# A change to a kernel

A Trainium2 kernel in raw Bass. Each change is traced through the code before it is run; then its result is given, and at the end why.

## The inputs

From the reference program:

~~~python
D_MODEL = 1024
BATCH = 1
SEQ = 256
DEPTH = 2
N_HEADS = 16
HEAD_DIM = D_MODEL // N_HEADS
N_KV_HEADS = 4
GROUP = N_HEADS // N_KV_HEADS
ROT_DIM = HEAD_DIM // 4
ROPE_THETA = 500000.0
WINDOW = 128
BLOCK = 128
CONV_WIDTH = D_MODEL
CONV_K = 3
D_FF = -(-8 * D_MODEL // (3 * 256)) * 256
Q_W = N_HEADS * HEAD_DIM
KV_W = N_KV_HEADS * HEAD_DIM
IN_COLS = Q_W + 2 * KV_W + 3 * CONV_WIDTH + 2 * D_MODEL
RMS_EPS = 1e-6
NEG_INF = -1e30
CHUNK = 64
N_A_LAYERS = DEPTH // 2
N_B_LAYERS = DEPTH - N_A_LAYERS
EPS = 1e-6
MA_HEADS = 8
MA_QK = 64
MA_V = D_MODEL // MA_HEADS
MA_CONV = 4
MA_QK_COLS = 2 * MA_HEADS * MA_QK
MA_PROJ = MA_QK_COLS + 2 * D_MODEL + 2 * MA_HEADS
SB_HEADS = 16
SB_DIM = D_MODEL // SB_HEADS
SB_BLOCK = 128
PEER_HEADS = 8
PEER_NKEYS = 128
PEER_EXPERTS = PEER_NKEYS * PEER_NKEYS
PEER_QDIM = 256
PEER_TOPK = 16
PEER_BLOCK = 128
_drawn_inputs = setup_inputs
def setup_inputs(seed=0):
    out = dict(first_inputs(seed))
    for name, value in second_inputs(seed + 1).items():
        if name != "x":
            out[name + "_2"] = value
    return out
def setup_inputs(seed=0):
    import zlib
    import numpy as np
    out = dict(_drawn_inputs(seed))
    spreads = {}
    factors = {'attn_sink': 8.0,
     'ada_b_2': 8.0,
     'norm_mix_g_2': 8.0,
     'norm_ffn_g_2': 8.0,
     'ma_hnorm_g_2': 8.0,
     'kv_ada_b_2': 8.0,
     'kv_norm_g_2': 8.0,
     'k_norm_g_2': 8.0,
     'sb_q_norm_g_2': 8.0}
    for name, (base, spread) in spreads.items():
        noise = np.random.default_rng([zlib.crc32(name.encode()), seed]).standard_normal(out[name].shape)
        drawn = base * np.exp(spread * noise) if base else spread * noise
        out[name] = __import__('jax').numpy.asarray(drawn.astype(out[name].dtype))
    for name, factor in factors.items():
        out[name] = (out[name] * factor).astype(out[name].dtype)
    return out
~~~

## The kernel

This version passes the check below. Parts that the changes do not touch are left out, as marked.

~~~python
import math
from contextlib import ExitStack
import numpy as np
import concourse.bass as bass
from concourse import mybir
F32 = mybir.dt.float32
F32R = mybir.dt.float32r
I32 = mybir.dt.int32
U32 = mybir.dt.uint32
ALU = mybir.AluOpType
ACT = mybir.ActivationFunctionType
AX = mybir.AxisListType
P = 128
D = 1024
SEQ = 256
NT = SEQ // P
KC = D // P
DEPTH = 2
# ... lines 19 to 25 left out
FC = D_FF // P
EPS = 1e-6
NEG = -1e30
R = 4
# ... lines 30 to 32 left out
CONVP_S, ATTNP_S, OUT_S, FFN_S, DOWN_S = 13, 15, 17, 19, 30
# ... lines 34 to 38 left out
D_UNITS = 4 + 4 + 4 + 4 + 4 + FC
A_UNITS = 4 + 2 + 4 + 6 + 4 + 4 + 4 + 4
G_PRE, G_FFN, CONVW = 0, KC, 2 * KC
NCOL = 2 * KC + 3 * KC
LSTM_HEADS, LSTM_QK, LSTM_V, LSTM_CONV = 8, 64, 128, 4
SB_HEADS, SB_DIM = 16, 64
PEER_HEADS, NKEYS, TOPK = 8, 128, 16
EXPERTS = NKEYS * NKEYS
ADA_CHUNKS = 2 * 6 * KC + 2 * KC
ADA_LAYER = ADA_CHUNKS // DEPTH
KV_ADA = 2 * 6 * KC
PICKS = PEER_HEADS * TOPK
RING = 8
HALF_RING = RING // 2
PART = 2
DIAGS = 8
CORE = 4
CHOICES = [[(0, 0, 2), (0, 2, 8)], [(0, 0, 8)], [(1, 0, 8)], [(1, 0, 8)]]
CHOICES_BEFORE = [0, 2, 3, 4, 5]
def counted(first, steps):
    out = []
    for name, n in steps:
# ... lines 61 to 72 stand in the diff
    return [(("core", i), CORE) for i in range(len(STICK_GROUPS[t]) + 2)]
def plan_of(t):
    out, q, step = ((3, 3, 4), (2, 2, 3))[t]
# ... lines 76 to 82 stand in the diff
N_MIX, N_FFN, N_KV, LCONV = 0, 2 * KC, 4 * KC, 5 * KC
NCOL2 = 5 * KC + LSTM_CONV * KC
# ... lines 85 to 95 stand in the diff
def build(nc, ins, out):
    ctx = ExitStack()
    with ctx:
        def sem(name):
            return ctx.enter_context(nc.semaphore(name))
# ... lines 101 to 110 left out
        hT = sb("hT", [P, KC, SEQ])
        wring = sb("wring", [P, R, KC, COLS])
        adac = sb("adac", [P, ADA_CHUNKS])
        adal = sb("adal", [P, ADA_LAYER])
        cols2 = sb("cols2", [P, NCOL2])
        adab = sb("adab", [P, ADA_CHUNKS])
        rsb = sb("rsb", [P, 32])
        modA = sb("modA", [P, 5, KC])
# ... lines 119 to 168 left out
        grows = sb("grows", [P, 3, D])
# ... lines 170 to 205 left out
        eidx = se("eidx", [P, NT, PICKS], I32)
# ... lines 207 to 209 left out
        gel = se("gel", [P, PICKS])
        ring_a = wring[:, R2:R].rearrange("p r k n -> p (r k n)").rearrange("p (r d) -> p r d", d=2 * D)
        ring_b = se("ring_b", [P, HALF_RING, 2 * D])
# ... lines 213 to 219 stand in the diff
        early.close()
        qpt = cand[:, :, :].rearrange("p h (a n) -> p (h a) n", a=2)
        def sk(name, shape, dt=F32):
            return sb(name, shape, dt)
        after = sk("after", [P, P])
# ... lines 225 to 235 left out
        pd = [psum("pd0"), psum("pd1")]
# ... lines 237 to 239 left out
        w_in_slot = [sem(f"w_in_slot{i}") for i in range(R)]
        w_free = sem("w_free")
# ... lines 242 to 244 left out
        cols_free, gain_free = sem("cols_free"), [sem("gain_free0"), sem("gain_free1")]
        pd_full, pd_free = sem("pd_full"), sem("pd_free")
        pa_full, pa_free = sem("pa_full"), sem("pa_free")
# ... lines 248 to 254 stand in the diff
        nm_ready, p_ready = sem("nm_ready"), sem("p_ready")
        pt_full, pt_ready = sem("pt_full"), sem("pt_ready")
        o_full, o_read = sem("o_full"), sem("o_read")
# ... lines 258 to 267 left out
        f_ready = sem("f_ready")
        whi_ready, wlo_ready = sem("whi_ready"), sem("wlo_ready")
        even_half_used, down_half_used = sem("even_half_used"), sem("down_half_used")
# ... lines 271 to 276 stand in the diff
        v_ready = sem("v_ready")
        qk_pre, qk_silu = sem("qk_pre"), sem("qk_silu")
        if_full, if_abs, if_log, if_sum, if_exp = sem("if_full"), sem("if_abs"), sem("if_log"), sem("if_sum"), sem("if_exp")
# ... lines 280 to 288 left out
        qp_ready, sc_ready, chosen = sem("qp_ready"), sem("sc_ready"), sem("chosen")
        g_arg, g_exp = sem("g_arg"), sem("g_exp")
        rows_free, wait_seen = sem("rows_free"), sem("wait_seen")
# ... lines 292 to 295 left out
        row_in = [sem(f"row_in{i}") for i in range(RING)]
# ... lines 297 to 312 left out
        def _(sp):
            for t in range(NT):
                sp.dma_start(x[:, t, :], ins["x"][0, t * P:(t + 1) * P, :]).then_inc(x_in, 16)
            sp.dma_start(ident[:, :], ins["c_ident"]).then_inc(ident_in, 16)
            def load(l, i, parts):
                sp.wait_ge(w_free, l * SLOTS_A + i + 1)
                for dst, src in parts:
                    sp.dma_start(dst, src).then_inc(w_in_slot[i % R], 16)
            def cut(w, l, c0, n, k0=0, k=KC):
                v = w[bass.ds(l, 1), k0 * P:(k0 + k) * P, c0:c0 + n]
                return v.rearrange("a (k p) n -> p (a k) n", p=P)
            def params(l):
                sp.wait_ge(cols_free, l + 1)
                sp.dma_start(cols[:, :], ins["cols_a"][bass.ds(l, 1)].rearrange("a p n -> p (a n)")).then_inc(cols_in, 16)
                sp.dma_start(sinks[:, :], ins["attn_sink"][bass.ds(l, 1), :].partition_broadcast(P).rearrange("p a h -> p (a h)")).then_inc(cols_in, 16)
            def gain(l, n):
                sp.wait_ge(gain_free[n], l + 1)
                sp.dma_start(post_gain[:, n, :], ins[("g_post_mix", "g_post_ffn")[n]][bass.ds(l, 1), :]
                             .partition_broadcast(P).rearrange("p a h -> p (a h)")).then_inc(gain_in[n], 16)
# ... lines 332 to 337 stand in the diff
                        params(l)
                    if i == 4:
                        for n in range(2):
                            gain(l, n)
                    if i < CONVP_S:
                        parts = [(slot(i), cut(ins["w_in"], l, i * COLS, COLS))]
                    elif i < FFN_S:
                        w, s0 = {0: ("w_conv_proj", CONVP_S), 1: ("w_attn_proj", ATTNP_S), 2: ("w_out", OUT_S)}[(i - CONVP_S) // 2]
                        parts = [(slot(i), cut(ins[w], l, (i - s0) * COLS, COLS))]
                    elif i < DOWN_S:
                        c0 = (i - FFN_S) * 256
                        parts = [(slot(i)[:, :, 0:256], cut(ins["w_gate"], l, c0, 256)),
                                 (slot(i)[:, :, 256:512], cut(ins["w_up"], l, c0, 256))]
                    else:
                        h, (k0, k) = (i - DOWN_S) // 3, DOWN_PIECES[(i - DOWN_S) % 3]
                        parts = [(slot(i)[:, 0:k, :], cut(ins["w_down"], l, h * COLS, COLS, k0, k))]
                    load(l, i, parts)
            def small_lstm():
                sp.wait_ge(x_ready, NT * (2 * DEPTH + 1))
                sp.dma_start(biglm[:, :], ins["c_biglm"]).then_inc(lstm_in, 16)
                sp.dma_start(wg[:, :, :], ins["ma_w_in_2"][0, :, 6 * COLS:6 * COLS + 16].rearrange("(k p) n -> p k n", p=P)).then_inc(lstm_in, 16)
                sp.dma_start(bif[:, :], ins["b_if"]).then_inc(lstm_in, 16)
                sp.dma_start(hng[:, :], ins["hnorm"]).then_inc(lstm_in, 16)
            def cols_of(name, n, l=0):
                w = ins[name]
# ... lines 363 to 373 stand in the diff
                sp.wait_ge(w_free, S2 + j + 1)
                sp.dma_start(slot(j), src).then_inc(w_in_slot[j % R], 16)
            sp.wait_ge(w_free, S2 + SLOTS_B + R)
            per_tile = (cols_of("kv_w_2", 4) + cols_of("sb_w_q_2", 2) + cols_of("sb_w_out_2", 2) + cols_of("peer_w_q_2", 4, 1))
            for m in range(NT * SLOTS_T):
                if m == R2:
                    sp.wait_ge(chosen, CHOICES_BEFORE[NT])
                    sp.dma_start(after[:, :], ins["c_after"]).then_inc(stick_in, 16)
                    sp.dma_start(tri[:, :], ins["c_tri"]).then_inc(stick_in, 16)
                    sp.dma_start(ones[:, :], ins["c_ones"]).then_inc(stick_in, 16)
                    sp.dma_start(qkg[:, 0, :], ins["k_norm_g_2"].rearrange("(a n) -> a n", a=1).partition_broadcast(P).rearrange("p a n -> p (a n)")).then_inc(stick_in, 16)
                    sp.dma_start(qkg[:, 1, :], ins["sb_q_norm_g_2"].partition_broadcast(P).rearrange("p a n -> p (a n)")).then_inc(stick_in, 16)
                    sp.dma_start(keysT[:, :, :], ins["keysT"][1]).then_inc(stick_in, 16)
                if m >= R2:
                    sp.wait_ge(w2_free, m - R2 + 1)
                sp.dma_start(wring[:, m % R2], per_tile[m % SLOTS_T]).then_inc(w2_in[m % R2], 16)
            for t in range(NT):
                sp.wait_ge(experts_done, NT + t + 1)
                sp.dma_start(out[0, t * P:(t + 1) * P, :], x[:, t, :]).then_inc(out_done, 16)
            sp.wait_ge(out_done, 16 * NT)
# ... lines 394 to 401 left out
        def _(pe):
            pe.sem_inc(w_free, R)
            pe.wait_ge(ident_in, 16)
            def transposes(u, base, src, dst_full):
                ring, full, free = base
                pe.wait_ge(free, u + 1)
                return [nc.tensor.transpose(ring[:, i * P:(i + 1) * P], src(i), ident[:, :]) for i in range(4)][-1].then_inc(full, 1)
            def weights(l, i):
                pe.wait_ge(w_in_slot[i % R], l * LANDED_LAYER[i % R] + landed(i))
            with pe.Fori(0, DEPTH) as l:
                nd, na, owed = [0], [0], [0]
                def used_up():
                    owed[0] += 1
                def mm(out_, lhsT, rhs, start, stop):
                    m = nc.tensor.matmul(out_, lhsT, rhs, start=start, stop=stop)
                    if owed[0] and not stop:
                        m.then_inc(w_free, 1)
                        owed[0] -= 1
                    return m
                def bank_d():
                    u = nd[0]
                    nd[0] += 1
                    pe.wait_ge(pd_free, l * D_UNITS + u + 1)
                    return pd[u % 2]
                def bank_a():
                    u = na[0]
                    na[0] += 1
                    pe.wait_ge(pa_free, l * A_UNITS + u + 1)
                    return pa[u % 2]
                def norm_transposes(n):
                    for t in range(NT):
                        pe.wait_ge(xn_ready, NT * (2 * l + n) + t + 1)
                        for j in range(2):
# ... lines 435 to 438 left out
                            m.then_inc(pd_full, 1)
# ... lines 440 to 455 left out
                for i in (Q_S, Q_S + 1, KV_S):
                    weights(l, i)
                    for t in range(NT):
                        if i == Q_S:
                            pe.wait_ge(hT_ready, NT * 2 * l + t + 1)
# ... lines 461 to 557 left out
                def split_row_outputs():
                    for n in range(FC, HALVES):
# ... lines 560 to 568 left out
                        for t in range(NT):
                            cut = slice(t * P, (t + 1) * P)
# ... lines 571 to 581 left out
                pe.wait_ge(hT_ready, NT * (2 * l + 2))
# ... lines 583 to 591 left out
                for i in range(FFN_S, DOWN_S):
                    banks = []
                    for half in range(2):
# ... lines 595 to 597 left out
                        for c in range(2):
# ... lines 599 to 601 left out
                            if half:
                                m.then_inc(pd_full, 1)
# ... lines 604 to 609 left out
            nd, na, owed = [DEPTH * D_UNITS], [DEPTH * A_UNITS], [0]
            def bank_d():
                u = nd[0]
                nd[0] += 1
                pe.wait_ge(pd_free, u + 1)
                return pd[u % 2]
            def bank_a():
                u = na[0]
                na[0] += 1
                pe.wait_ge(pa_free, u + 1)
                return pa[u % 2]
            def mm(out_, lhsT, rhs, start, stop):
                m = nc.tensor.matmul(out_, lhsT, rhs, start=start, stop=stop)
                if owed[0] and not stop:
                    m.then_inc(w_free, 1)
                    owed[0] -= 1
                return m
            def weights(j):
                pe.wait_ge(w_in_slot[j % R], DEPTH * LANDED_LAYER[j % R] + 16 * (j // R + 1))
# ... lines 629 to 648 left out
            def tile_columns(bank, full, src):
                for half in range(2):
                    b = bank()
                    for i in range(4):
                        c = 4 * half + i
                        m = nc.tensor.transpose(b[:, i * P:(i + 1) * P], src[:, c * P:(c + 1) * P], ident[:, :])
                    m.then_inc(full, 1)
            def gate_row(c0):
                for half in range(2):
                    b = bank_a()
                    for i in range(4):
                        c = c0 + 4 * half + i
# ... lines 661 to 676 stand in the diff
                        for k in range(KC):
# ... lines 678 to 686 stand in the diff
                row_unit(bank_d(), 7, 0, hT, pd_full, weights)
                pe.wait_ge(yT_ready, 2)
                row_unit(bank_d(), 6, 1, hT, pd_full)
                columns_of_tile(0)
                row_unit(bank_d(), 7, 1, hT, pd_full)
                pe.wait_ge(thT_ready, 1)
                queries(0, 0)
                rows_back(0)
                queries(0, 1)
                pe.wait_ge(experts_in, 32)
# ... lines 697 to 711 stand in the diff
                owed[0] = 0
                gate_row(8 * KC)
            def rows_back(t):
                for half in range(2):
                    b = bank_a()
                    for i in range(4):
                        m = nc.tensor.transpose(b[:, i * P:(i + 1) * P], hT[:, 4 * half + i, t * P:(t + 1) * P], ident[:, :])
                    m.then_inc(pa_full, 1)
            def key_bank(q, q4):
                b = bank_a()
                for i in range(4):
                    hp = 4 * q4 + i
                    m = nc.tensor.matmul(b[:, i * P:(i + 1) * P], q(hp), keysT[:, hp % 2, :], start=True, stop=True)
                m.then_inc(pa_full, 1)
            def key_scores(q):
                for q4 in range(4):
                    key_bank(q, q4)
            for t in range(NT):
# ... lines 730 to 735 stand in the diff
                col_unit(bank_d(), s // 2, s % 2, hT, pd_full)
            pe.wait_ge(lstm_in, 64)
            for g in range(2):
                for k in range(KC):
                    m = mm(pr[0][0:LSTM_HEADS, g * SEQ:(g + 1) * SEQ], wg[:, k, g * LSTM_HEADS:(g + 1) * LSTM_HEADS], hT[:, k, :],
                           k == 0, k == KC - 1)
            m.then_inc(if_full, 1)
            for j in range(2, 4):
                weights(j)
                for t in range(NT):
                    row_unit(bank_a(), j, t, hT, pa_full)
            pe.wait_ge(if_exp, 1)
            for i in range(4):
                src = (gg, gm)[i // 2]
# ... lines 750 to 774 left out
            def gate_half(h):
# ... lines 776 to 779 left out
                for k in range(KC // 2 * (h % 2), KC // 2 * (h % 2 + 1)):
                    m = mm(gate_bank[-1][:, :], hT[:, k, t * P:(t + 1) * P], slot(j)[:, k, :], k == 0, k == KC - 1)
                if not first:
                    m.then_inc(pd_full, 1)
                    owed[0] += t
            for h in range(LSTM_HEADS + 1):
                if h < LSTM_HEADS:
                    lstm_scores(h)
# ... lines 788 to 794 stand in the diff
            multiplied_rows = [0]
            def weighted(tt, k, late=True):
                while multiplied_rows[0] < tt * PICKS + (multiplied(k) if late else k):
                    q = multiplied_rows[0]
                    multiplied_rows[0] += 1
                    if q % PICKS == 0 and tt:
                        pe.wait_ge(sums_read, tt)
                    pe.wait_ge(diag_ready, q + 1)
                    for half in range(2):
                        m = nc.tensor.matmul(pr[half][:, :], diag[:, q % DIAGS, :], row(q)[:, D + half * 512:D + (half + 1) * 512],
                                             start=(q % PICKS == 0), stop=(q % PICKS == PICKS - 1))
                    m.then_inc(rows_free, 1)
                if k == PICKS:
                    pe.drain().then_inc(sums_full, 1)
            def weights2(m):
                pe.wait_ge(w2_in[m % R2], 16 * (m // R2 + 1))
# ... lines 811 to 819 left out
            def second_layer(t):
                m0, cut = t * SLOTS_T, slice(t * P, (t + 1) * P)
# ... lines 822 to 827 left out
                for j in range(6):
                    src = hkT[:, :, :] if j < 4 else hT[:, :, cut]
# ... lines 830 to 907 left out
                pe.wait_ge(qp_ready, 4 * NT + t + 1)
# ... lines 909 to 916 left out
        def _(act):
            act.sem_inc(pa_free, 2)
            def squares(e):
                nc.scalar.preload_act_table_set(ROOTS)
                for t in range(NT):
# ... lines 922 to 924 left out
                    nc.scalar.activation(rsx[:, t:t + 1], ssx[:, t:t + 1], ACT.Abs_reciprocal_sqrt, bias=EPS, scale=1.0 / D).then_inc(ss_ready, 1)
# ... lines 926 to 929 left out
            with act.Fori(0, DEPTH) as l:
                na = [0]
                def take():
                    u = na[0]
                    na[0] += 1
                    act.wait_ge(pa_full, l * A_UNITS + u + 1)
                    return pa[u % 2][:, :]
                def row_squares(n):
                    nc.scalar.preload_act_table_set(ROOTS)
                    for k, (t, half) in enumerate(ROWS_BY[n]):
# ... lines 940 to 945 left out
                        else:
                            nc.scalar.activation(rsm[:, t:t + 1], ssm[:, t, 1:2], ACT.Abs_reciprocal_sqrt, bias=ms[:, t:t + 1],
                                                 scale=1.0 / D).then_inc(ssm_ready, 1)
                        act.drain()
                for s in range(3):
                    for t in range(NT):
                        m = nc.scalar.copy(zrow[:, t, s * 512:(s + 1) * 512], take()).then_inc(pa_free, 1)
                act.drain()
                act.sem_inc(qk_ready, 1)
                for j in range(4):
                    nc.scalar.copy(cbT[:, 2 * j:2 * j + 2, :].rearrange("p c n -> p (c n)"), take()).then_inc(pa_free, 1)
                for j in range(4):
                    nc.scalar.copy(qT[:, 2 * j:2 * j + 2, :].rearrange("p c n -> p (c n)"), take()).then_inc(pa_free, 1)
                for j in range(2):
                    nc.scalar.copy(kT[:, 2 * j:2 * j + 2, :].rearrange("p c n -> p (c n)"), take()).then_inc(pa_free, 1)
                act.drain()
                act.sem_inc(qk_ready, 1)
                for s in range(16):
                    i = CC_S + s // 2
                    j = s % 4
                    dst = {0: ccT, 2: sga, 3: sgb}.get(s // 4)
                    if dst is not None:
                        func = ACT.Copy if dst is ccT else ACT.Sigmoid
                        d = dst[:, 2 * j:2 * j + 2, :].rearrange("p c n -> p (c n)")
                        nc.scalar.activation(d, take(), func).then_inc(pa_free, 1)
# ... lines 971 to 983 left out
                for j in range(4):
                    nc.scalar.copy(oT[:, 2 * j:2 * j + 2, :].rearrange("p c n -> p (c n)"), take()).then_inc(pa_free, 1)
                act.drain()
                act.sem_inc(o_used, 1)
                def upper_parts(h):
                    i = FFN_S + h // 2
                    if h % 2 == 0:
                        act.wait_ge(w_in_slot[i % R], l * LANDED_LAYER[i % R] + landed(i))
# ... lines 992 to 996 left out
                    nc.scalar.copy(whi[:, h % 2, ks, :], raw).then_inc(whi_ready, 1)
# ... lines 998 to 1002 left out
                for u in range(FC):
                    if u % 2 == 0:
                        upper_parts(u + 2)
                    act.wait_ge(pd_full, l * D_UNITS + 20 + u + 1)
                    act.wait_ge(silu_free, l * FC + u + 1)
                    nc.scalar.activation(silu[:, u % 2, :], pd[u % 2][:, 0:SEQ], ACT.Silu).then_inc(silu_ready, 1)
# ... lines 1009 to 1016 left out
            def take():
                u = na[0]
                na[0] += 1
                act.wait_ge(pa_full, u + 1)
                return pa[u % 2][:, :]
            def flat(v):
                return v.rearrange("p c n -> p (c n)")
            def experts_first():
# ... lines 1025 to 1027 left out
                def query(t, j):
                    nc.scalar.copy(flat(qp0[:, t, 4 * j:4 * j + 4, :]), take()).then_inc(pa_free, 1)
                    act.drain().then_inc(qp_ready, 1)
                def key(t, q4):
                    nc.scalar.copy(flat((sc, sc1)[t][:, 4 * q4:4 * q4 + 4, :]), take()).then_inc(pa_free, 1)
                    act.drain().then_inc(sc_ready, 1)
                query(0, 0)
                rows_back(0)
                query(0, 1)
# ... lines 1037 to 1054 stand in the diff
                if seeded:
                    act.drain()
                    nc.scalar.activation(rsx[:, t:t + 1], ssx[:, t:t + 1], ACT.Abs_reciprocal_sqrt, bias=EPS, scale=1.0 / D)
                act.drain().then_inc(tss_ready, 1)
            def rows_back(t):
                for half in range(2):
                    nc.scalar.copy(hrow[:, t, half * 512:(half + 1) * 512], take()).then_inc(pa_free, 1)
            def exponents(n, t, h0, h1):
                act.wait_ge(g_arg, n + 1)
                nc.scalar.activation(wexp[:, t, h0:h1], wexp[:, t, h0:h1], ACT.Exp).then_inc(g_exp, 1)
            gated = [0]
            def gelus(tt, k):
                while gated[0] < (tt * PICKS + k) // PART:
                    g = gated[0]
                    gated[0] += 1
                    p = g * PART % PICKS
                    act.wait_ge(dots_ready, g + 1)
                    nc.scalar.activation(gel[:, p:p + PART], dots[:, p:p + PART], ACT.Gelu)
                    act.drain()
                    for i in range(p, p + PART):
                        nc.scalar.activation(gel[:, i:i + 1], gel[:, i:i + 1], ACT.Copy,
                                             scale=wexp[:, g * PART // PICKS % NT, i // TOPK, i % TOPK:i % TOPK + 1])
                    act.drain()
                    for q in range(g * PART, (g + 1) * PART):
# ... lines 1079 to 1084 stand in the diff
            nc.scalar.activation(gl[:, :], ge[:, :], ACT.Ln, bias=1.0).then_inc(if_log, 1)
            def silu_columns(j):
                act.wait_ge(qk_pre, j + 1)
                nc.scalar.activation(qkT[:, 2 * j:2 * j + 2, :], qkT[:, 2 * j:2 * j + 2, :], ACT.Silu).then_inc(qk_silu, 1)
            def v_rows(j, t):
                nc.scalar.copy(vaug[:, t, 4 * j:4 * j + 4, 0:LSTM_V], take().rearrange("p (h v) -> p h v", v=LSTM_V)).then_inc(pa_free, 1)
# ... lines 1091 to 1100 left out
            nc.scalar.activation(gm[:, :], gm[:, :], ACT.Exp, scale=-1.0).then_inc(if_exp, 1)
            for h in range(LSTM_HEADS + 1):
                if h < LSTM_HEADS:
                    act.wait_ge(d_pre, h + 1)
                    nc.scalar.activation(Dt[:, h % 2, :], Dt[:, h % 2, :], ACT.Exp, scale=-1.0).then_inc(d_ready, 1)
                if h:
# ... lines 1107 to 1111 left out
                    m.then_inc(pa_free, 1)
                    act.drain()
                if h and h % 2 == 0:
                    u = DEPTH * D_UNITS + 8 + h // 2 - 1
                    j, t = (h // 2 - 1) // NT, (h // 2 - 1) % NT
                    act.wait_ge(pd_full, u + 1)
                    nc.scalar.copy(so[:, t, j * 512:(j + 1) * 512], pd[u % 2][:, :]).then_inc(pd_free, 1)
# ... lines 1119 to 1126 stand in the diff
                    b = take()
                    for i in range(4):
                        c = 4 * half + i
                        m = nc.scalar.activation(hT[:, c, t * P:(t + 1) * P], b[:, i * P:(i + 1) * P], ACT.Copy, scale=hng[:, c:c + 1])
                    m.then_inc(pa_free, 1)
                act.drain().then_inc(yT_ready, 1)
            experts_first()
            gelus(0, PLAN[0]["part", 7])
            exponents(1, 0, *CHOICES[0][1][1:])
            gelus(0, PLAN[0]["choose", 7])
# ... lines 1137 to 1139 left out
            def second_layer(t):
                tile_squares(t, experts_done)
                cut = slice(t * P, (t + 1) * P)
                tt, at = 1 + t, PLAN[1 + t]
                gelus(tt, at["col1"])
                for n, dst in enumerate((krow[:, :], vrow[:, t], qrow[:, :])):
                    for j in range(2):
                        nc.scalar.copy(dst[:, j * 512:(j + 1) * 512], take()).then_inc(pa_free, 1)
# ... lines 1148 to 1150 left out
                for dst in (skT[:, :, cut], sqT(t)):
                    for half in range(2):
                        nc.scalar.copy(dst[:, 4 * half:4 * half + 4, :], take().rearrange("p (c n) -> p c n", n=P)).then_inc(pa_free, 1)
# ... lines 1154 to 1156 left out
                for i in range(len(groups) + 2):
                    gelus(tt, at["core", i])
                    nc.scalar.preload_act_table_set("natural_log_exp_and_others")
                    if i < len(groups):
# ... lines 1161 to 1167 left out
                        nc.scalar.activation(az[:, r, :], az[:, r, :], ACT.Ln, bias=1.0).then_inc(sL_ready, 1)
# ... lines 1169 to 1172 left out
                for half in range(2):
                    nc.scalar.copy(xn[:, t, half * 512:(half + 1) * 512], take()).then_inc(pa_free, 1)
                act.drain().then_inc(ty_rows, 1)
                gelus(tt, at["o"])
                for half in range(2):
                    nc.scalar.copy(hT[:, 4 * half:4 * half + 4, cut], take().rearrange("p (c n) -> p c n", n=P)).then_inc(pa_free, 1)
# ... lines 1179 to 1183 left out
                for j in range(4):
                    nc.scalar.copy(flat(qpt[:, 4 * j:4 * j + 4, :]), take()).then_inc(pa_free, 1)
                    gelus(tt, at["q", j])
                act.drain().then_inc(qp_ready, 1)
                for j in range(4):
                    nc.scalar.copy(flat(sc[:, 4 * j:4 * j + 4, :]), take()).then_inc(pa_free, 1)
# ... lines 1190 to 1196 left out
            gelus(3, PICKS)
        @block.gpsimd
        def _(pool):
            pool.wait_ge(c_ready, 1)
            with pool.Fori(0, ADA_CHUNKS // 2) as i:
                for a in range(2):
                    pool.wait_ge(ada_free, 2 * i + a + 1)
                    pool.sem_inc(wait_seen, 1)
                    pool.dma_start(aring[:, a, :], ins["ada_rows"][bass.ds(2 * i + a, 1)].rearrange("a p n -> p (a n)")).then_inc(ada_in[a], 16)
# ... lines 1206 to 1221 stand in the diff
            dve.sem_inc(cols_free, 1)
            for n in range(2):
                dve.sem_inc(gain_free[n], 1)
# ... lines 1225 to 1263 left out
            with dve.Fori(0, DEPTH) as l:
                nd = [0]
                nada = [0]
                def modulation(n):
                    for _ in range(n):
                        j = nada[0]
                        nada[0] += 1
                        dve.wait_ge(ada_in[j % 2], 16 * (ADA_LAYER // 2) * l + 16 * (j // 2) + 16)
                        nc.vector.tensor_tensor_reduce(out=aring[:, j % 2, :], in0=aring[:, j % 2, :], in1=crow[:, :], scale=1.0, scalar=0.0,
                                                       op0=ALU.mult, op1=ALU.add, accum_out=adal[:, j:j + 1]).then_inc(ada_free, 1)
                def take():
                    u = nd[0]
                    nd[0] += 1
                    dve.wait_ge(pd_full, l * D_UNITS + u + 1)
                    return pd[u % 2]
# ... lines 1279 to 1282 left out
                def norm(n, g):
                    normed_rows(2 * l + n)
                    for t in range(NT):
                        cut = slice(t * P, (t + 1) * P)
                        for j in range(2):
# ... lines 1288 to 1290 left out
                            nc.vector.tensor_tensor(hT[:, c, cut], b[:, :].rearrange("p (c n) -> p c n", c=4), gb, ALU.mult).then_inc(pd_free, 1)
# ... lines 1292 to 1297 left out
                        dve.sem_inc(hT_ready, 1)
                def add_rows(n):
                    dve.wait_ge(gain_in[n], 16 * l + 16)
                    for t in range(NT):
# ... lines 1302 to 1304 left out
                        for half in range(2):
                            cut = slice(half * 512, (half + 1) * 512)
                            nc.vector.scalar_tensor_tensor(xn[:, t, cut], pr[2 * t + half][:, :], rsm[:, t:t + 1],
                                                           post_gain[:, n, cut], ALU.mult, ALU.mult).then_inc(row_read, 1)
                        dve.drain()
                        nc.vector.tensor_tensor(x[:, t, :], x[:, t, :], xn[:, t, :], ALU.add).then_inc(x_ready, 1)
# ... lines 1311 to 1369 left out
                def conv(j):
                    b = take()
                    dve.wait_ge(cc_ready, 4 * l + j + 1)
                    nc.vector.tensor_tensor(uT[:, 2 * j:2 * j + 2, 1:SEQ + 1], b[:, :].rearrange("p (c n) -> p c n", c=2),
                                            ccT[:, 2 * j:2 * j + 2, :], ALU.mult).then_inc(pd_free, 1)
# ... lines 1375 to 1402 left out
                for j in range(4):
# ... lines 1404 to 1407 left out
                    nc.vector.tensor_tensor(v, b[:, :], v, ALU.mult).then_inc(pd_free, 1)
# ... lines 1409 to 1411 left out
                for j in range(4):
# ... lines 1413 to 1415 left out
                    nc.vector.tensor_tensor(v, b[:, :], v, ALU.mult).then_inc(pd_free, 1)
# ... lines 1417 to 1425 left out
                for u in range(FC):
# ... lines 1427 to 1430 left out
                    f = hT[:, u % 2, :]
                    nc.vector.tensor_tensor(f, b[:, SEQ:2 * SEQ], silu[:, u % 2, :], ALU.mult).then_inc(pd_free, 1)
# ... lines 1433 to 1437 left out
                    if u % 2:
                        lower_parts(u + 2)
                    modulation(1)
# ... lines 1441 to 1449 stand in the diff
                u = nd[0]
# ... lines 1451 to 1458 stand in the diff
                return adac[:, c:c + KC]
            for n in range(5):
                c = KV_ADA + KC if n == 4 else ((n // 2) * 6 + 3 * (n % 2) + 1) * KC
                g = N_KV if n == 4 else (N_MIX, N_FFN)[n % 2] + (n // 2) * KC
                nc.vector.scalar_tensor_tensor(modA[:, n, :], adac[:, c:c + KC], 1.0, cols2[:, g:g + KC], ALU.add, ALU.mult)
            dve.drain()
            dve.sem_inc(mod_ready, 1)
            def norm(n, outs):
# ... lines 1467 to 1481 stand in the diff
                b = take()
                nc.vector.tensor_tensor(xn[:, t, c], b[:, :], grows[:, g, c], ALU.mult).then_inc(pd_free, 1)
            def gated_sum(t, done):
                dve.drain()
                nc.vector.tensor_tensor(x[:, t, :], x[:, t, :], xn[:, t, :], ALU.add).then_inc(done, 1)
# ... lines 1487 to 1500 left out
            def tile_modulated(outs, between=lambda n: None):
                for half in range(2):
                    b = take()
                    for m, dst in outs:
                        for i in range(4):
                            c = 4 * half + i
                            nc.vector.tensor_scalar(dst[:, c, :], b[:, i * P:(i + 1) * P], modA[:, m, c:c + 1], shift(m)[:, c:c + 1],
                                                    ALU.mult, ALU.add)
                    dve.drain()
                    dve.sem_inc(pd_free, 1)
                    between(2)
                dve.sem_inc(thT_ready, 1)
# ... lines 1513 to 1530 left out
            for j in range(KC // 2):
                b = take()
                nc.vector.tensor_copy(preT[:, 2 * j:2 * j + 2, LSTM_CONV - 1:], b[:, :].rearrange("p (c n) -> p c n", c=2)).then_inc(pd_free, 1)
# ... lines 1534 to 1541 left out
            for j in range(KC // 2):
                for k in range(LSTM_CONV):
                    for c in range(2):
                        cc = 2 * j + c
                        w = cols2[:, LCONV + LSTM_CONV * cc + k:LCONV + LSTM_CONV * cc + k + 1]
                        dst = qkT[:, cc, :] if k == LSTM_CONV - 1 else lcv[:, c, :]
# ... lines 1548 to 1612 left out
            tile_normed(0, 0, True)
            gated_half(1, 0, 0)
            tile_modulated([(1, hT[:, :, 0:P])])
# ... lines 1616 to 1622 stand in the diff
                dve.drain()
                spread()
                for i in heads:
                    nc.vector.max_index(idxs(i)[:, 0:8], vals(i)[:, 0:8], src(i))
                    nc.vector.match_replace(src(i), vals(i)[:, 0:8], src(i), -3e38)
                dve.drain()
                spread()
                for i in heads:
                    nc.vector.max(vals(i)[:, 8:16], src(i))
# ... lines 1632 to 1637 left out
            def choose(n, t, spread=lambda: None):
# ... lines 1639 to 1673 left out
                nc.vector.tensor_tensor(eidx[:, t, p], ef[:, 0, p], ef[:, 1, p], ALU.add)
# ... lines 1675 to 1678 left out
                nc.vector.tensor_reduce(wsum[:, h], wexp[:, t, h], AX.X, ALU.add)
                dve.drain()
                nc.vector.reciprocal(wsum[:, h], wsum[:, h])
                dve.drain()
                nc.vector.tensor_tensor(wexp[:, t, h], wexp[:, t, h], wsum[:, h].unsqueeze(2).to_broadcast([P, nh, TOPK]), ALU.mult)
# ... lines 1684 to 1690 stand in the diff
                    m.then_inc(dots_ready, 1)
            def picks(tt, k):
                while dotted[0] < tt * PICKS + k:
# ... lines 1694 to 1696 left out
            def spread_over(tt, name):
                i = [0]
                def step():
                    picks(tt, PLAN[tt][name, i[0]])
                    i[0] += 1
                return step
            def finish(tt):
                t = tt % NT
                if tt + 1 < DEPTH * NT:
                    picks(tt + 1, PLAN[tt + 1]["first"])
                dve.wait_ge(sums_full, tt + 1)
                for half in range(2):
                    c = slice(half * 512, (half + 1) * 512)
                    nc.vector.tensor_tensor(xn[:, t, c], pr[half][:, :], grows[:, 1 + tt // NT, c], ALU.mult)
                dve.drain()
                dve.sem_inc(sums_read, 1)
                nc.vector.tensor_tensor(x[:, t, :], x[:, t, :], xn[:, t, :], ALU.add)
# ... lines 1714 to 1719 stand in the diff
            finish(0)
            def second_layer(t):
                tt, at = 1 + t, PLAN[1 + t]
                cut = slice(t * P, (t + 1) * P)
# ... lines 1724 to 1726 left out
                def heads_normed(v, n, scale):
# ... lines 1728 to 1813 left out
def kernel(**inputs):
# ... lines 1815 to 1831 left out
    arrays, ins = {}, {}
    for name, v in sent.items():
        arrays[f"in_{name}"] = np.ascontiguousarray(v)
        ins[name] = nc.dram_tensor(f"in_{name}", v.shape, mybir.dt.from_np(v.dtype), kind="ExternalInput").ap()
# ... lines 1836 to 1838 left out
~~~

## The check

Each version is built for the chip and then run in the instruction-level simulator with its race detector on. The run must end, and the outputs must be finite and agree with the reference within bounds. A version can fail by a data race, a semaphore race, a deadlock, NaN or inf, wrong values, a read of memory that it has not written, or a refusal by the build. The simulator fills memory that was never written with NaN and refuses most reads of bytes that still belong to an earlier tile.

## Change 1, to the kernel above

~~~diff
--- before.py
+++ after.py
@@ -61,12 +61,6 @@
         first += n
         out.append((name, first))
     return dict(out)
-def entry(q):
-    return q % HALF_RING if q < RING else q % RING
-def ring_use(q):
-    return sum(entry(i) == entry(q) for i in range(q + 1))
-def ring_last(q):
-    return max([i for i in range(max(0, q - RING), q) if entry(i) == entry(q)], default=-1)
 def choice(name, n):
     return [((name, i), n) for i in range(11)]
 def groups_of(t):
@@ -76,7 +70,7 @@
     return counted(0, [("first", 2), ("norm", 2), ("cols", 4), ("col0", 2), ("col1", 2)] + [(("in", j), 3) for j in range(6)]
                    + [("heads", 2)] + groups_of(t) + [("o", 2), ("out0", out), ("out1", out), ("fnorm", 2), ("fcols", 2), ("fcol0", 1), ("fcol1", 1)]
                    + [(("q", j), q) for j in range(4)] + [("keys", 2)] + choice("choose", step))
-EARLY = (0, 2, 4, 6)
+ORDER_1, EARLY = (2, 3, 0, 1), (0, 2, 4, 8)
 def multiplied(k):
     return k if k == PICKS else max(0, (k - 1) // PART * PART)
 S2 = DEPTH * SLOTS_A
@@ -85,11 +79,11 @@
 PEER_A_UNITS = 4 + 8 + 8 + 2
 LSTM_A_UNITS = 6 + 4 + LSTM_HEADS + 4
 TILE_A_UNITS = 10 + 2 + 2 + 2 + 4 + 4
-SLOTS_B, R2, SLOTS_T = 16, 2, 12
+SLOTS_B, KEPT, R2, SLOTS_T = 14, 12, 2, 12
 STICK_GROUPS = [[[h + p + 2 * i for i in range(4)] for h in (0, 8) for p in range(2)],
                 [[h + p + 2 * i for i in range(2)] for h in (0, 4, 8, 12) for p in range(2)]]
 STICK_BEFORE = [0, len(STICK_GROUPS[0])]
-PLAN = [counted(0, [(("part", i), n) for i, n in enumerate((0, 2, 2, 2, 2, 2, 2, 3, 3, 3, 3))] + choice("choose", 4)),
+PLAN = [counted(0, [(("part", i), n) for i, n in enumerate((2, 2, 2, 2, 2, 2, 2, 2, 3, 3, 3))] + choice("choose", 4)),
         plan_of(0), plan_of(1), {"first": 2}]
 assert max(max(p.values()) for p in PLAN) <= PICKS
 STICK_FULL = [DEPTH * A_UNITS + LSTM_A_UNITS + PEER_A_UNITS + TILE_A_UNITS * t + 11 for t in range(NT)]
@@ -213,7 +207,7 @@
         diag = junk[:, :].rearrange("p (r n) -> p r n", n=P)
         assert DIAGS * P == D
         def row(q):
-            return (ring_b, ring_a)[entry(q) // HALF_RING][:, entry(q) % HALF_RING, :]
+            return (ring_b, ring_a)[q % RING // HALF_RING][:, q % HALF_RING, :]
         early = ExitStack()
         qp0 = sb("qp0", [P, NT, 2 * PEER_HEADS, P], F32, early)
         sc1 = sb("sc1", [P, 2 * PEER_HEADS, NKEYS], F32, early)
@@ -248,7 +242,7 @@
         x_ready = sem("x_ready")
         ss_ready = sem("ss_ready")
         xn_ready = sem("xn_ready")
-        hT_ready = sem("hT_ready")
+        hT_ready, hT_upper = sem("hT_ready"), sem("hT_upper")
         rope_done = sem("rope_done")
         qk_ready = sem("qk_ready")
         sc_full, sc_seen, sc_read = sem("sc_full"), sem("sc_seen"), sem("sc_read")
@@ -271,6 +265,7 @@
         out_done = sem("out_done")
         c_in, c_ready = sem("c_in"), sem("c_ready")
         ada_in, ada_free, ada_ready = [sem("ada_in0"), sem("ada_in1")], sem("ada_free"), sem("ada_ready")
+        adab_in = sem("adab_in")
         cols2_in, lstm_in, stick_in, experts_in = sem("cols2_in"), sem("lstm_in"), sem("stick_in"), sem("experts_in")
         mod_ready = sem("mod_ready")
         grows_ready = sem("grows_ready")
@@ -332,6 +327,7 @@
             sp.dma_start(crow[:, :], ins["c_2"].partition_broadcast(P).rearrange("p a n -> p (a n)")).then_inc(c_in, 16)
             sp.dma_start(mask8[:, :, :], ins["c_mask8"]).then_inc(const_in, 16)
             sp.dma_start(cs[:, :, :, :], ins["c_cs"]).then_inc(const_in, 16)
+            sp.dma_start(adab[:, :], ins["ada_bias"]).then_inc(adab_in, 16)
             with sp.Fori(0, DEPTH) as l:
                 for i in range(SLOTS_A):
                     if i == 0:
@@ -363,11 +359,10 @@
                 w = w[l] if len(w.shape) == 3 else w
                 return [w[:, c * COLS:(c + 1) * COLS].rearrange("(k p) n -> p k n", p=P) for c in range(n)]
             sp.dma_start(cols2[:, :], ins["cols_b"]).then_inc(cols2_in, 16)
-            sp.dma_start(adab[:, :], ins["ada_bias"]).then_inc(cols2_in, 16)
-            for j, src in enumerate(cols_of("ma_w_in_2", 6) + cols_of("ma_w_out_2", 2) + 2 * cols_of("peer_w_q_2", 4)):
+            for j, src in enumerate(cols_of("ma_w_in_2", 6) + cols_of("ma_w_out_2", 2) + cols_of("peer_w_q_2", 4) + cols_of("peer_w_q_2", 2)):
                 if j == R:
                     small_lstm()
-                if j == SLOTS_B - 4:
+                if j == KEPT - 1:
                     sp.wait_ge(mixed, 1)
                     sp.dma_start(keysT[:, :, :], ins["keysT"][0]).then_inc(experts_in, 16)
                     sp.dma_start(iota[:, :], ins["c_iota"]).then_inc(experts_in, 16)
@@ -661,16 +656,12 @@
                         m = nc.tensor.matmul(b[:, i * P:(i + 1) * P], adac[:, c:c + 1].to_broadcast([P, P]), ident[:, :],
                                              start=True, stop=True)
                     m.then_inc(pa_full, 1)
-            def gate_rows():
-                pe.wait_ge(mod_ready, 1)
-                for c0 in (2 * KC, 5 * KC, 11 * KC):
-                    gate_row(c0)
             def experts_first():
                 def columns_of_tile(t):
                     pe.wait_ge(txn_ready, t + 1)
                     tile_columns(bank_d, pd_full, xn[:, t])
                 def queries(t, j):
-                    m = NT * 4 + t * 4 + j
+                    m = NT * 4 + j + (4 if t and j < 2 else 0)
                     weights(m)
                     b = bank_a()
                     for c in range(4):
@@ -678,9 +669,9 @@
                             i = mm(b[:, c * P:(c + 1) * P], slot(m)[:, k, c * P:(c + 1) * P], hT[:, k, t * P:(t + 1) * P],
                                    k == 0, k == KC - 1)
                     i.then_inc(pa_full, 1)
-                    owed[0] += 1
+                    owed[0] += 1 if t or j < 2 else 0
                 def keys(t, q4):
-                    pe.wait_ge(qp_ready, 4 * t + q4 + 1)
+                    pe.wait_ge(qp_ready, 4 * t + (4 if t else q4 + 1))
                     key_bank(lambda hp: qp0[:, t, hp, :], q4)
                 pe.wait_ge(yT_ready, 1)
                 row_unit(bank_d(), 6, 0, hT, pd_full, weights)
@@ -697,15 +688,17 @@
                 keys(0, 0)
                 queries(0, 2)
                 keys(0, 1)
+                queries(0, 3)
                 columns_of_tile(1)
-                queries(0, 3)
                 keys(0, 2)
+                for c0 in (5 * KC, 11 * KC):
+                    gate_row(c0)
+                keys(0, 3)
                 pe.wait_ge(thT_ready, 2)
                 rows_back(1)
-                keys(0, 3)
-                for j in range(4):
+                for j, k in zip(ORDER_1, EARLY):
                     queries(1, j)
-                    weighted(0, EARLY[j], False)
+                    weighted(0, k, False)
                 for q4 in range(4):
                     keys(1, q4)
                 pe.drain().then_inc(w_free, 1)
@@ -730,6 +723,7 @@
                 pe.wait_ge(xn_ready, NT * 2 * DEPTH + t + 1)
                 tile_columns(bank_d, pd_full, xn[:, t])
             pe.wait_ge(hT_ready, NT * (2 * DEPTH + 1))
+            pe.wait_ge(hT_upper, NT)
             for s in range(4):
                 if s % 2 == 0:
                     weights(s // 2)
@@ -788,7 +782,7 @@
                 if h:
                     gate_half(h - 1)
                     lstm_values(h - 1)
-            gate_rows()
+            gate_row(2 * KC)
             for t in range(NT):
                 pe.wait_ge(y_rows, t + 1)
                 tile_columns(bank_a, pa_full, xn[:, t])
@@ -1037,18 +1031,22 @@
                 key(0, 0)
                 query(0, 2)
                 key(0, 1)
+                exponents(0, 0, *CHOICES[0][0][1:])
                 query(0, 3)
                 key(0, 2)
+                for g in (1, 2):
+                    gate_rows(g)
+                key(0, 3)
                 rows_back(1)
-                key(0, 3)
-                exponents(0, 0, *CHOICES[0][0][1:])
-                for j in range(4):
+                for j, k in zip(ORDER_1, EARLY):
                     query(1, j)
-                    gelus(0, EARLY[j])
+                    gelus(0, k)
                 for q4 in range(4):
                     key(1, q4)
+                gate_rows(0)
+            def gate_rows(g):
                 for half in range(2):
-                    nc.scalar.copy(grows[:, 0, half * 512:(half + 1) * 512], take()).then_inc(pa_free, 1)
+                    nc.scalar.copy(grows[:, g, half * 512:(half + 1) * 512], take()).then_inc(pa_free, 1)
             def tile_squares(t, done, seeded=False):
                 act.wait_ge(done, t + 1)
                 nc.scalar.activation(xn[:, t, :], x[:, t, :], ACT.Square, accum_out=ssx[:, t:t + 1])
@@ -1079,6 +1077,16 @@
                         if q >= DIAGS:
                             act.wait_ge(rows_free, q - DIAGS + 1)
                         nc.scalar.activation(diag[:, q % DIAGS, :], ident[:, :], ACT.Copy, scale=gel[:, q % PICKS:q % PICKS + 1]).then_inc(diag_ready, 1)
+            act.wait_ge(mod_ready, 1)
+            for t in range(NT):
+                u = DEPTH * D_UNITS + 2 * t + 1
+                act.wait_ge(pd_full, u + 1)
+                for i in range(4):
+                    c = 4 + i
+                    m = nc.scalar.activation(hT[:, c, t * P:(t + 1) * P], pd[u % 2][:, i * P:(i + 1) * P], ACT.Identity,
+                                             scale=modA[:, 0, c:c + 1], bias=adac[:, c:c + 1])
+                m.then_inc(pd_free, 1)
+                act.drain().then_inc(hT_upper, 1)
             act.wait_ge(if_abs, 1)
             nc.scalar.activation(ge[:, :], ge[:, :], ACT.Exp, scale=-1.0)
             act.drain()
@@ -1119,8 +1127,7 @@
             act.drain().then_inc(num_ready, 1)
             for t in range(NT):
                 nc.scalar.activation(so[:, t, :], so[:, t, :], ACT.Sigmoid).then_inc(so_ready, 1)
-            for half in range(6):
-                nc.scalar.copy(grows[:, half // 2, (half % 2) * 512:(half % 2 + 1) * 512], take()).then_inc(pa_free, 1)
+            gate_rows(0)
             act.drain().then_inc(grows_ready, 1)
             for t in range(NT):
                 for half in range(2):
@@ -1206,16 +1213,16 @@
             for tt in range(DEPTH * NT):
                 for p in range(PICKS):
                     q = tt * PICKS + p
-                    if q == RING + HALF_RING:
-                        pool.wait_ge(w_free, S2 + SLOTS_B + R)
+                    if q == HALF_RING:
+                        pool.wait_ge(w_free, S2 + KEPT + R)
                     for i, (_, h0, _) in enumerate(CHOICES[tt]):
                         if p == h0 * TOPK:
                             pool.wait_ge(chosen, CHOICES_BEFORE[tt] + i + 1)
-                    if q >= HALF_RING and ring_last(q) >= 0:
-                        pool.wait_ge(rows_free, ring_last(q) + 1)
+                    if q >= RING:
+                        pool.wait_ge(rows_free, q - RING + 1)
                     pool.sem_inc(wait_seen, 1)
                     pool.indirect_dma_start(out=row(q), out_offset=None, in_=ins["peer_uv"],
-                                            in_offset=bass.IndirectOffsetOnAxis(ap=eidx[:, tt % NT, p:p + 1], axis=0)).then_inc(row_in[entry(q)], 16)
+                                            in_offset=bass.IndirectOffsetOnAxis(ap=eidx[:, tt % NT, p:p + 1], axis=0)).then_inc(row_in[q % RING], 16)
         @block.vector
         def _(dve):
             dve.sem_inc(pd_free, 2)
@@ -1441,9 +1448,10 @@
                 for h in range(FC + 2, HALVES):
                     lower_parts(h)
                     modulation(1)
+                dve.wait_ge(adab_in, 16)
+                dve.drain()
+                nc.vector.tensor_tensor(adac[:, bass.ds(l * ADA_LAYER, ADA_LAYER)], adal[:, :], adab[:, bass.ds(l * ADA_LAYER, ADA_LAYER)], ALU.add)
                 add_rows(1)
-                nc.vector.tensor_copy(adac[:, bass.ds(l * ADA_LAYER, ADA_LAYER)], adal[:, :])
-                dve.drain()
                 assert (nd[0], nada[0]) == (D_UNITS, ADA_LAYER)
             nd = [DEPTH * D_UNITS]
             def take():
@@ -1451,8 +1459,7 @@
                 nd[0] += 1
                 dve.wait_ge(pd_full, u + 1)
                 return pd[u % 2]
-            dve.wait_ge(cols2_in, 32)
-            nc.vector.tensor_tensor(adac[:, :], adac[:, :], adab[:, :], ALU.add)
+            dve.wait_ge(cols2_in, 16)
             dve.drain()
             def shift(n):
                 c = KV_ADA if n == 4 else ((n // 2) * 6 + 3 * (n % 2)) * KC
@@ -1467,15 +1474,14 @@
                 normed_rows(2 * DEPTH + n)
                 for t in range(NT):
                     cut = slice(t * P, (t + 1) * P)
-                    for j in range(2):
-                        b = take()
-                        for m, dst in outs:
-                            for i in range(4):
-                                c = 4 * j + i
-                                nc.vector.tensor_scalar(dst[:, c, cut], b[:, i * P:(i + 1) * P], modA[:, m, c:c + 1], shift(m)[:, c:c + 1],
-                                                        ALU.mult, ALU.add)
-                        dve.drain()
-                        dve.sem_inc(pd_free, 1)
+                    b = take()
+                    nd[0] += 1
+                    for m, dst in outs:
+                        for c in range(4):
+                            nc.vector.tensor_scalar(dst[:, c, cut], b[:, c * P:(c + 1) * P], modA[:, m, c:c + 1], shift(m)[:, c:c + 1],
+                                                    ALU.mult, ALU.add)
+                    dve.drain()
+                    dve.sem_inc(pd_free, 1)
                     dve.sem_inc(hT_ready, 1)
             def gated_half(t, g, half):
                 c = slice(half * 512, (half + 1) * 512)
@@ -1616,7 +1622,6 @@
             gated_half(1, 0, 1)
             gated_sum(1, mixed)
             tile_normed(1, 1, True)
-            tile_modulated([(1, hT[:, :, P:SEQ])])
             def top16(src, vals, idxs, heads, spread):
                 for i in heads:
                     nc.vector.max(vals(i)[:, 0:8], src(i))
@@ -1684,7 +1689,7 @@
                 dve.drain()
             dotted = [0]
             def dot(q):
-                dve.wait_ge(row_in[entry(q)], 16 * ring_use(q))
+                dve.wait_ge(row_in[q % RING], 16 * (q // RING + 1))
                 m = nc.vector.tensor_tensor_reduce(out=row(q)[:, 0:D], in0=row(q)[:, 0:D], in1=hrow[:, q // PICKS % NT, :], scale=1.0,
                                                    scalar=0.0, op0=ALU.mult, op1=ALU.add, accum_out=dots[:, q % PICKS:q % PICKS + 1])
                 if q % PART == PART - 1:
@@ -1714,6 +1719,7 @@
                 dve.drain()
                 dve.sem_inc(experts_done, 1)
             choose(0, 0)
+            tile_modulated([(1, hT[:, :, P:SEQ])])
             choose(1, 0, spread_over(0, "part"))
             choose(2, 1, spread_over(0, "choose"))
             picks(0, PICKS)
~~~

### Trace

1. Hunks in order.
- `entry`, `ring_use`, `ring_last` go; ring entry is `q % RING`, touching `row`, `row_in`, `rows_free`.
- `ORDER_1=(2,3,0,1)`, `EARLY=(0,2,4,8)`; `SLOTS_B` 16→14, `KEPT=12`; the PLAN part counts change.
- New semaphores `hT_upper`, `adab_in`; `adab` is loaded before the layer loop.
- SP streams 14 second-part slots and loads `keysT` at j=11.
- PE: `gate_rows` and its `mod_ready` wait go; queries of tile 1 reuse slots 10 and 11; gate rows 5·KC and 11·KC move into the expert section; it waits for `hT_upper`.
- ACT: `gate_rows(g)` is used at three places; it takes over the upper four columns of the first second-part norm, from the odd `pd` units, incrementing `pd_free`.
- Pool: waits for `S2 + KEPT + R` at q=4, and for `rows_free` from q=8.
- DVE: the bias is added inside the loop; `norm` takes only even units; `tile_modulated` of tile 1 moves after `choose(0, 0)`.

2. Weight slots. For t=0, m is 8..11. For t=1, j=2,3 give m=10,11 and j=0,1 give 12,13. Those lie in ring slots 0,1,2,3 for 8..11 and 0,1 for 12,13. Load 12 waits `w_free` S2+13, which is 9 second-part releases past the initial R=4. The release of slot 8 rides on the first matmul of `queries(0, 1)`. Load 13 needs 10, given by `queries(0, 2)`. Since `owed` adds 0 for (0,2) and (0,3), slots 2 and 3 stay held. Queries (1,2), (1,3), (1,0), (1,1) then owe one each; the last is paid by `pe.drain().then_inc(w_free, 1)`. The total is 14 releases, so SP's `S2 + SLOTS_B + R` = S2+18 is met exactly.

3. Can Pool gather into `ring_a` (slots 2, 3) while query weights are still read? At q=4 it waits S2+16, meaning 12 releases. The twelfth rides on the first matmul of `queries(1, 0)`, after (1,2) and (1,3). The Trainium skill (TensorE: Matmul & The Clock Gate) says matmuls complete in program order, so the reads are over.

4. Does the early multiplication hang? After (1,3) PE needs diag rows 0,1: gathers 0..3 go to `ring_b` without the slot wait. After (1,0) it needs rows 2,3, also ungated. After (1,1) it needs rows 4..7, whose gate opened at the first matmul of (1,0). DVE supplies two dots per `part` step: 2, 4, 6, 8. ACT has the same order and calls `gelus(0, k)` with 0, 2, 4, 8. Gather q=8 waits `rows_free` 1, previous holder row 0, and its semaphore value is 16·2. No cycle appears.

5. Moved choice. DVE `choose(0, 0)` needs the first key bank and `g_exp`; ACT reaches `exponents(0, ...)` after `key(0, 1)`. PE gets that far without `thT_ready` 2. DVE then modulates tile 1 and releases PE. Tile-1 keys wait `qp_ready` 8, correct because the queries arrive in order 2,3,0,1. Inner waits of `choose` are left out.

6. Gate rows. Is `adac` ordered for PE without the removed `mod_ready` wait? PE waits `hT_ready` before the first columns, and DVE raises that after `mod_ready` and drains, so yes. `grows[:, 1]` is read in `finish(0)` after `sums_full`. That follows PE waits on `diag_ready`, and ACT makes the diags after `gate_rows(1)` with the drain of `key(0, 3)` between. Row 0 for 2·KC is published by `grows_ready`.

7. Bias. `adab_in` is raised once to 16 and waited in both trips. `dve.drain()` precedes the read of `adal`, 56 columns at l·56 in both `adac` and `adab`. The drain in `add_rows(1)` and the one after `cols2_in` 16 order later reads of `adac`. Whether all modulations precede `add_rows(1)` depends partly on lines left out; the printed part shows none inside `add_rows`.

8. `keysT` at j=11 still waits `mixed` 1; load 10 before it waits S2+11. What it overlays is left out, so nothing is concluded.

9. Upper half on ACT. Let B = DEPTH·D_UNITS. Units are B (tile 0 low, `pd[0]`), B+1 (tile 0 high, `pd[1]`), B+2, B+3; D_UNITS is 20+22=42, so parity holds. ACT uses u = B+1 and B+3, DVE uses B and B+2 through `nd[0] += 1`. The operands are legal: PSUM read, SBUF scale and bias, `modA[:, 0, c]` and shift `adac[:, c]` with c=4..7, both after `mod_ready`. `hT_upper` NT covers PE's later reads of `hT`.

10. Who may satisfy PE's `pd_free`? It starts at 2, so for unit u PE waits `pe.wait_ge(pd_free, u + 1)`, meaning u−1 releases. For B+2 one release beyond B is required, and it must be that of unit B. DVE frees B with `dve.sem_inc(pd_free, 1)` after its `tensor_scalar`s and drain. ACT frees B+1 with `m.then_inc(pd_free, 1)`. Does anything put ACT's release behind DVE's? ACT waits `mod_ready` and `pd_full` B+2, both independent of DVE's reading of unit B. PE fills B+1 without asking whether B was read. So ACT's increment alone can bring `pd_free` to B+3, and PE may transpose into `pd[0]` under DVE's read.

11. Does `xn_ready` close it? PE waits for tile 1's rows before B+2, but DVE calls `normed_rows(...)` for the norm ahead of its loop of takes. That increment therefore does not follow the read of unit B. `hT_upper` and `hT_ready` are waited only after both tiles. Nothing printed closes it.

12. Unit B+3 is exposed the other way. It waits two releases, intended as B and B+1, yet DVE's B and B+2 also make two while ACT may still read `pd[1]`. Earlier mixing of releasers differs: ACT's `so` copies handle consecutive units by themselves, after the column units DVE feeds into the LSTM. Here two engines alternate on one counter.

13. Ranking: slots, gather ring, gate rows and bias close on printed lines. The alternating `pd_free` releases leave a wait that either of two unordered increments can meet, on every run. The PSUM overlap they permit depends on timing, since DVE starts on the earlier bank and may well finish first. The forecast is therefore a semaphore race on `pd_free` in the first second-part norm, with a data race on `pd` as the neighbouring possibility.

Verdict before the run: it fails with a semaphore race (chance of passing: 13 in 100).

### Result

The version failed with a semaphore race.

~~~text
SemaphoreRace: PE (I-3130) waits for semaphore $115 pd_free >= 87, which can be met by Activation (I-6928) (incremented it to 87) and also by DVE (I-13766) (incremented it to 88): on hardware the wait may pass after either.
~~~

## Trying a fix

Steps 10 and 12 found it. With B = 84, `pd_free >= 87` is PE's wait for unit 86. Activation's 87 is its release of unit 85; DVE's 88 is unit 84's. The repair tried here orders the releases as 84, 85, 86, 87, across both engines.

~~~diff
--- before.py
+++ after.py
@@ -1086,6 +1086,8 @@
                     m = nc.scalar.activation(hT[:, c, t * P:(t + 1) * P], pd[u % 2][:, i * P:(i + 1) * P], ACT.Identity,
                                              scale=modA[:, 0, c:c + 1], bias=adac[:, c:c + 1])
-                m.then_inc(pd_free, 1)
-                act.drain().then_inc(hT_upper, 1)
+                act.drain()
+                act.wait_ge(hT_ready, NT * 2 * DEPTH + t + 1)
+                act.sem_inc(pd_free, 1)
+                act.sem_inc(hT_upper, 1)
             act.wait_ge(if_abs, 1)
             nc.scalar.activation(ge[:, :], ge[:, :], ACT.Exp, scale=-1.0)
@@ -1482,4 +1484,6 @@
                                                     ALU.mult, ALU.add)
                     dve.drain()
+                    if t:
+                        dve.wait_ge(hT_upper, t)
                     dve.sem_inc(pd_free, 1)
                     dve.sem_inc(hT_ready, 1)
~~~

ACT releases unit 85 or 87 only after `hT_ready` 9 or 10, which DVE raises behind its release of 84 or 86. DVE releases 86 only after `hT_upper` 1, raised behind 85. Each uncounted release therefore follows the counted ones. The waits form a forward chain, so no deadlock appears, and both engines still compute their halves before waiting. The main risk is a second fault hidden later, in the rearranged expert section. Chance of passing: 77 in 100.

The patched version passed the check.

The run confirms that the four releases now come in a safe order; the patched version was not run on a chip. The patch cures the fault. Each engine now waits for the other's release, but ACT's start on tile 1's upper half is held no further: PE's wait for unit 87 needs unit 84's release with or without the patch. PE's waits on `hT_ready` and `hT_upper` before unit 88 put all four releases ahead of it, so no bank depends on ACT's second new wait. Without that wait the release of unit 87 would not be ordered after the release of unit 86, though both would still be ahead of PE's wait for unit 88; leaving it out was not tried.

## Why change 1 failed

The deciding rule: an increment that a wait did not count, and that could meet it in place of one that it counted, must be ordered after that wait, or after the increments that it counted. The message applies it to `pd_free`. Before the change DVE took all four units of this norm in order and was their only releaser.

A chip can be harmed: PE may write a bank DVE is still reading, which the Trainium skill (PSUM — Partial Sum Buffer) describes as `PSUM_COLLISION` with wrong reads. The overlap itself is not run.

The trace in hindsight. The forecast before the first run was right, by the right cause. Steps 10, 11 and 12 decide it, and they hold. Step 10 has "ACT's increment alone can bring `pd_free` to B+3", and the result answers whether something unseen orders the two releases: nothing does. Step 13 guessed that DVE "may well finish first"; in the failing run ACT's increment came first. The mirror case of step 12, on unit B+3, is not named by the message; the patched version closes it with DVE's wait on `hT_upper`. Step 5 on `choose`, step 7 on the modulations and step 8 on `keysT` leaned on left-out lines; the patched version keeps those parts, so they did no harm there under the check.

To carry over. When two engines increment the same free count, work out for each wait which increments it is meant to count, and see that every other increment that could meet it instead is ordered after that wait or after the ones it counts.
